# A change to a kernel

A Trainium2 kernel in Tile. Each change is traced through the code before it is run; then its result is given, and at the end why.

## The inputs

From the reference program:

~~~python
D_MODEL = 1024
BATCH = 1
SEQ = 512
DEPTH = 1
GRID_W = 64
CTX_LEN = 256
NA_HEADS = 8
NA_HEAD_DIM = 64
NA_WIDTH = NA_HEADS * NA_HEAD_DIM
NA_KH = 8
NA_KW = 16
NA_QB_W = 16
NA_KB_W = NA_QB_W + NA_KW
NA_NCB = GRID_W // NA_QB_W
HG_HEADS = 4
HG_DK = 128
HG_WIDTH = HG_HEADS * HG_DK
HG_CHUNK = 64
MIX_WIDTH = NA_WIDTH + HG_WIDTH
IN_COLS = 3 * NA_WIDTH + 5 * HG_WIDTH
PEER_HEADS = 8
PEER_NKEYS = 128
PEER_EXPERTS = PEER_NKEYS * PEER_NKEYS
PEER_TOPK = 16
PEER_DQ = 256
PEER_BLOCK = 128
N_MOD = 6
EPS = 1e-6
kernel_name = "hybrid_natten_hgrn2_peer_dit_layer"
_drawn_inputs = setup_inputs
def setup_inputs(seed: int = 0) -> dict:
    key = jax.random.key(seed)
    ks = jax.random.split(key, 18)
    def nrm(k, shape, scale):
        return jax.random.normal(k, shape, jnp.float32) * scale
    return {
        'x': nrm(ks[0], (BATCH, SEQ, D_MODEL), 1.0),
        'c': nrm(ks[1], (BATCH, D_MODEL), 1.0),
        'ctx': nrm(ks[2], (BATCH, CTX_LEN, D_MODEL), 1.0),
        'c_ctx': nrm(ks[3], (D_MODEL,), 1.0),
        'w_mod': nrm(ks[4], (DEPTH, D_MODEL, N_MOD * D_MODEL), 0.5 * D_MODEL ** -0.5),
        'b_mod': nrm(ks[5], (DEPTH, N_MOD * D_MODEL), 0.01),
        'norm1': 1.0 + nrm(ks[6], (DEPTH, D_MODEL), 0.05),
        'norm2': 1.0 + nrm(ks[7], (DEPTH, D_MODEL), 0.05),
        'w_in': nrm(ks[8], (DEPTH, D_MODEL, IN_COLS), D_MODEL ** -0.5),
        'w_out': nrm(ks[9], (DEPTH, MIX_WIDTH, D_MODEL), MIX_WIDTH ** -0.5),
        'na_rpb': nrm(ks[10], (DEPTH, NA_HEADS, 2 * NA_KH - 1, 2 * NA_KW - 1), 0.2),
        'hg_lb': nrm(ks[11], (DEPTH + 1, 2, HG_WIDTH), 1.0),
        'hg_norm': 1.0 + nrm(ks[12], (DEPTH, HG_WIDTH), 0.05),
        'peer_wq': nrm(ks[13], (DEPTH, D_MODEL, PEER_HEADS * PEER_DQ), D_MODEL ** -0.5),
        'peer_keys': nrm(ks[14], (DEPTH, PEER_HEADS, 2, PEER_NKEYS, PEER_DQ // 2), (PEER_DQ // 2) ** -0.5),
        'peer_u': nrm(ks[15], (DEPTH, PEER_EXPERTS, D_MODEL), D_MODEL ** -0.5),
        'peer_v': nrm(ks[16], (DEPTH, PEER_EXPERTS, D_MODEL), PEER_HEADS ** -0.5),
        'norm_f': 1.0 + nrm(ks[17], (D_MODEL,), 0.05),
    }
def setup_inputs(seed=0):
    import zlib
    import numpy as np
    out = dict(_drawn_inputs(seed))
    spreads = {}
    factors = {'ctx': 2.84,
     'b_mod': 5.42,
     'norm1': 5.128,
     'norm2': 18.254,
     'na_rpb': 8.0,
     'hg_lb': 5.21,
     'hg_norm': 6.628}
    for name, (base, spread) in spreads.items():
        noise = np.random.default_rng([zlib.crc32(name.encode()), seed]).standard_normal(out[name].shape)
        drawn = base * np.exp(spread * noise) if base else spread * noise
        out[name] = jnp.asarray(drawn.astype(out[name].dtype))
    for name, factor in factors.items():
        out[name] = (out[name] * factor).astype(out[name].dtype)
    return out
~~~

## The kernel

This version passes the check below. Parts that the changes do not touch are left out, as marked.

~~~python
import itertools
from contextlib import ExitStack
import numpy as np
import concourse.bass as bass
import concourse.tile as tile
from concourse import mybir
from concourse._compat import with_exitstack
from concourse.masks import make_identity
F32 = mybir.dt.float32
F32R = mybir.dt.float32r
F16 = mybir.dt.float16
U32 = mybir.dt.uint32
I32 = mybir.dt.int32
AF = mybir.ActivationFunctionType
ALU = mybir.AluOpType
AX = mybir.AxisListType
PSUM = bass.MemoryType.PSUM
P = 128
D = 1024
KT = D // P
T = 512
TC = 256
NT = T // P
GW = 64
ROWS = T // GW
NAH, NAD = 8, 64
HGH = 4
NL = 7
PH, NK, TOPK = 8, 128, 16
EPS = 1e-6
NEG = -1.0e30
UP = 2.0 ** 62
VBLOCKS = ((0, 1), (2, 3), (4, 5), (6, 7), (1, 4), (3, 6))
WINDOW = ((0, 1), (1, 4), (2, 5), (2, 3))
WTYPE = (0, 1, 1, 2)
def act_tables(tc, name):
    tc.keep_in_program_order(tc.nc.scalar.preload_act_table_set(name))
LN_EXP = "natural_log_exp_and_others"
def split(nc, hi, lo, src, hi_eng=None, lo_eng=None):
    if hi_eng is nc.scalar or hi_eng is None:
        nc.scalar.activation(out=hi, in_=src, func=AF.Copy)
    else:
        hi_eng.tensor_copy(out=hi, in_=src)
    (lo_eng or nc.vector).tensor_tensor(out=lo, in0=src, in1=hi.bitcast(F32), op=ALU.subtract)
def mm3(nc, out, lhs, rhs, n, start=True, stop=True):
    for k in range(n):
        (lh, ll), (rh, rl) = lhs(k), rhs(k)
        nc.tensor.matmul(out=out, lhsT=lh, rhs=rh, start=start and k == 0, stop=False)
        nc.tensor.matmul(out=out, lhsT=lh, rhs=rl, start=False, stop=False)
        nc.tensor.matmul(out=out, lhsT=ll, rhs=rh, start=False, stop=stop and k == n - 1)
def rstd_newton(nc, room, ss, n, eng):
    v, y, t = room
    nc.vector.tensor_scalar(out=v, in0=ss, scalar1=1.0 / n, scalar2=EPS, op0=ALU.mult, op1=ALU.add)
    nc.scalar.activation(out=t, in_=v, func=AF.Ln)
    nc.scalar.activation(out=y, in_=t, func=AF.Exp, scale=-0.5)
    eng.tensor_tensor(out=t, in0=y, in1=y, op=ALU.mult)
    eng.tensor_tensor(out=t, in0=t, in1=v, op=ALU.mult)
    nc.vector.tensor_scalar(out=t, in0=t, scalar1=-0.5, scalar2=1.5, op0=ALU.mult, op1=ALU.add)
    eng.tensor_tensor(out=y, in0=y, in1=t, op=ALU.mult)
    return y
@with_exitstack
def layer(ctx: ExitStack, tc: tile.TileContext, a: dict):
    nc = tc.nc
    const = ctx.enter_context(tc.tile_pool(name="const", bufs=1))
    ident = const.tile([P, P], F32, name="ident")
    make_identity(nc, ident)
    ones = const.tile([P, P], F32, name="ones")
    nc.vector.memset(ones, 1.0)
    cols = const.tile([P, a["cols"].shape[1]], F32, name="cols")
    nc.sync.dma_start(out=cols, in_=a["cols"])
    bmod = cols[:, 0:48]
    n1c, n2c, hgc = cols[:, 48:56], cols[:, 56:64], cols[:, 64:68]
    ccols = cols[:, 68:84].rearrange("p (k c) -> p k c", c=2)
    modx = const.tile([P, 48], F32, name="modx")
    modc = const.tile([P, 16], F32, name="modc")
    s1x = const.tile([P, KT], F32, name="s1x")
    s1c = const.tile([P, KT], F32, name="s1c")
    s2x = const.tile([P, KT], F32, name="s2x")
    proj_pool = tc.tile_pool(name="proj", bufs=1)
    proj = proj_pool.__enter__()
    ff = [proj.tile([P, 4, 512], F32, name=f"ff{d}") for d in range(2)]
    ffc = [proj.tile([P, 2, 512], F32, name=f"ffc{d}") for d in range(2)]
    vi = proj.tile([P, 4, 512], F32, name="vi")
    vic = proj.tile([P, 2, 512], F32, name="vic")
    kna = proj.tile([P, 4, T], F32, name="kna")
    knac = proj.tile([P, 4, TC], F32, name="knac")
    vna = proj.tile([P, 6, 512], F32, name="vna")
    vnac = proj.tile([P, 2, 512], F32, name="vnac")
    qh = proj.tile([P, 4, T], F32, name="qh")
    sg = proj.tile([P, 4, T], F32, name="sg")
    qna = proj.tile([P, 4, T], F32, name="qna")
    dram = ctx.enter_context(tc.tile_pool(name="dram", bufs=1, space=bass.MemoryType.DRAM))
    v_dram = dram.tile([T, 512], F32, name="v_dram")
    input_projection(tc, a, const, ident, ones, cols, bmod, n1c, hgc, ccols, modx, modc, s1x, s1c,
                     ff, ffc, vi, vic, kna, knac, vna, vnac, qh, sg, qna, v_dram)
    right = ExitStack()
    early = right.enter_context(tc.tile_pool(name="early", bufs=2, side="right", reuse_waits="tile"))
    mixp = right.enter_context(tc.tile_pool(name="mixp", bufs=1, side="right", reuse_waits="tile"))
    mix = mixp.tile([P, KT, T], F32, name="mix")
    mixers(tc, a, early, ident, ones, ff, ffc, vi, vic, kna, knac, vna, vnac, qh, sg, qna, mix)
    proj_pool.__exit__(None, None, None)
    h2p = ctx.enter_context(tc.tile_pool(name="h2p", bufs=1, reuse_waits="tile"))
    h2 = [h2p.tile([P, KT, T], F32R, name=f"h2{i}") for i in range(2)]
    hg = h2p.tile([P, D], F32, name="hg")
    xnat = dram.tile([T, D], F32, name="xnat")
    nc.vector.tensor_tensor(out=modx[:, 16:48], in0=modx[:, 16:48], in1=bmod[:, 16:48], op=ALU.add)
    nc.vector.scalar_tensor_tensor(out=s2x, in0=modx[:, 32:40], scalar=1.0, in1=n2c, op0=ALU.add, op1=ALU.mult)
    output_projection(tc, a, ident, ones, modx, s2x, mix, h2, hg, xnat)
    right.close()
    experts(tc, ctx, a, dram, ident, modx, h2, hg, xnat)
def pairs(n):
    return [(x, y) for x in range(n) for y in range(n // (x + 1))]
NEAR, NC_ = len(pairs(8)), len(pairs(TOPK))
WBLK = 32
REP = 4
GSCALE = 2.0 ** 14
ND = NT - 1
GRP = 4
NG = NK // GRP
TD = ND * P
class Retrieval:
    def __init__(self, tc, ctx, a):
        nc = self.nc = tc.nc
        self.tc, self.a = tc, a
        self.pool = lambda c, name, bufs, **kw: c.enter_context(tc.tile_pool(name=name, bufs=bufs, reuse_waits="tile", **kw))
        one = self.pool(ctx, "r1", 1)
        self.top = one.tile([P, NT, PH, TOPK], F32, name="top")
        self.ex = one.tile([P, NT, PH, TOPK], F32, name="ex")
    def top16(self, vals, ids, src):
        nc = self.nc
        rest = self.wk.tile([P, NK], F32, name="rest", bufs=2)[:, 0:src.shape[-1]]
        nc.vector.max(vals[:, 0:8], src)
        nc.vector.max_index(ids[:, 0:8], vals[:, 0:8], src)
        nc.vector.match_replace(rest, vals[:, 0:8], src, -3.0e38)
        nc.vector.max(vals[:, 8:16], rest)
        nc.vector.max_index(ids[:, 8:16], vals[:, 8:16], rest)
    def run(self, h2, step):
        nc, a = self.nc, self.a
        with ExitStack() as ctx:
            w = Weights(self.tc, ctx, a["wq"], WQB, 256)
            wk = self.wk = self.pool(ctx, "rwk", 1)
            ps = self.pool(ctx, "rps", 2, space=PSUM)
            at = wk.tile([P, NC_ + NEAR], F32, name="at")
            nc.scalar.dma_start(out=at, in_=a["at"])
            self.at_all = wk.tile([P, NC_, 8], F16, name="at_all")
            self.at_near = wk.tile([P, NEAR, 8], F16, name="at_near")
            for dst, sl in ((self.at_all, slice(0, NC_)), (self.at_near, slice(NC_, NC_ + NEAR))):
                nc.gpsimd.tensor_copy(out=dst, in_=at[:, sl][:, :, None].to_broadcast(list(dst.shape)))
            ranking = iter(())
            cols = []
            def load(p):
                if p < PH:
                    w.load(p, pin=p > 0)
                    cols.append([w.col(c) for c in range(2)])
            load(0)
            for p in range(PH):
                keys = wk.tile([P, 2, NK], F32, name="keys", bufs=2)
                nc.sync.dma_start(out=keys, in_=a["keys"][:, 2 * p:2 * p + 2])
                s = wk.tile([P, 2, NT, NK], F32, name="score", bufs=2)
                for c in range(2):
                    qp = ps.tile([P, T], F32, name="qp")
                    mm3(nc, qp, cols[p][c], lambda k: tuple(t[:, k] for t in h2), KT)
                    q = wk.tile([P, T], F32, name="q", bufs=2)
                    nc.scalar.activation(out=q, in_=qp, func=AF.Copy)
                    sp = ps.tile([P, NT, NK], F32, name="sp")
                    for m in range(NT):
                        nc.tensor.matmul(out=sp[:, m], lhsT=q[:, m * P:(m + 1) * P], rhs=keys[:, c], start=True, stop=True)
                    if c:
                        load(p + 1)
                    nc.scalar.activation(out=s[:, c], in_=sp, func=AF.Copy)
                if p < PH - 1:
                    step()
                if p % 2 == 0:
                    val = wk.tile([P, NT, 2, 2, TOPK], F32, name="val", bufs=2)
                    idx = wk.tile([P, NT, 2, 2, TOPK], U32, name="idx", bufs=2)
                for m in range(NT):
                    for c in range(2):
                        self.top16(val[:, m, p % 2, c], idx[:, m, p % 2, c], s[:, c, m])
                        next(ranking, None)
                if p % 2:
                    for _ in ranking:
                        pass
                    rows = lambda t: t.rearrange("p m h c k -> p (m h) c k")
                    ranking = self.rank(p - 1, rows(val), rows(idx))
            for _ in ranking:
                pass
    def add_pairs(self, eng, dst, src, n):
        x = at = 0
        while x < n:
            ny = n // (x + 1)
            nx = sum(1 for u in range(x, n) if n // (u + 1) == ny)
            shape = [P, src.shape[1], nx, ny]
            eng.tensor_tensor(out=dst[:, :, at:at + nx * ny].rearrange("p r (x y) -> p r x y", y=ny),
                              in0=src[:, :, 0, x:x + nx][:, :, :, None].to_broadcast(shape),
                              in1=src[:, :, 1, 0:ny][:, :, None, :].to_broadcast(shape), op=ALU.add)
            x, at = x + nx, at + nx * ny
    def rank(self, p, val, idx):
        nc, wk, R = self.nc, self.wk, 2 * NT
        idf = wk.tile([P, R, 2, TOPK], F32, name="idf")
        nc.gpsimd.tensor_scalar(out=idf[:, :, 0], in0=idx[:, :, 0], scalar1=float(NK), scalar2=None, op0=ALU.mult)
        nc.gpsimd.tensor_copy(out=idf[:, :, 1], in_=idx[:, :, 1])
        cand = wk.tile([P, R, NC_], F32, name="cand")
        cide = wk.tile([P, R, NC_], F32, name="cide")
        near = wk.tile([P, R, NEAR], F32, name="near")
        self.add_pairs(nc.vector, cand, val, TOPK)
        yield
        self.add_pairs(nc.gpsimd, near, idf, 8)
        self.add_pairs(nc.gpsimd, cide, idf, TOPK)
        pos = wk.tile([P, R, TOPK], U32, name="pos")
        posf = wk.tile([P, R, TOPK], F16, name="posf")
        sums = [0] * R
        for r in range(R):
            self.top16(self.top[:, r // 2, p + r % 2], pos[:, r], cand[:, r])
            if r % 2:
                yield
        nc.vector.tensor_copy(out=posf, in_=pos)
        late = None
        for r in range(0, R, 2):
            hits = []
            for k0, n, at, e in ((0, NEAR, self.at_near, near), (8, NC_, self.at_all, cide)):
                shape = [P, 2, n, 8]
                hot = wk.tile(shape, F16, name=f"hot{k0}")
                hit = wk.tile(shape, F32, name=f"hit{k0}", bufs=2)
                sl = slice(k0, k0 + 8)
                nc.vector.tensor_tensor(out=hot, in0=at[:, None].to_broadcast(shape),
                                        in1=posf[:, r:r + 2, sl][:, :, None, :].to_broadcast(shape), op=ALU.is_equal)
                eng = nc.vector if p == PH - 2 and (r // 2, k0) in LASTV else nc.gpsimd
                eng.tensor_tensor(out=hit, in0=hot, in1=e[:, r:r + 2][:, :, :, None].to_broadcast(shape), op=ALU.mult)
                hits.append((self.ex[:, r // 2, p:p + 2, sl], hit))
            yield
            for out, hit in late or ():
                nc.vector.tensor_reduce(out=out, in_=hit.rearrange("p h n k -> p h k n"), axis=AX.X, op=ALU.add)
            late = hits
        yield
        for out, hit in late:
            nc.vector.tensor_reduce(out=out, in_=hit.rearrange("p h n k -> p h k n"), axis=AX.X, op=ALU.add)
    def softmax(self, wk):
        nc = self.nc
        top = self.top.rearrange("p m h k -> p (m h) k")
        sm = wk.tile([P, NT * PH], F32, name="sm")
        bc = lambda t: t.to_broadcast([P, NT * PH, TOPK])
        mx = wk.tile([P, NT * PH], F32, name="mx")
        nc.vector.tensor_copy(out=mx, in_=top[:, :, 0])
        nc.vector.tensor_tensor(out=top, in0=top, in1=bc(mx[:, :, None]), op=ALU.subtract)
        nc.scalar.activation(out=top, in_=top, func=AF.Exp)
        nc.vector.tensor_reduce(out=sm, in_=top, axis=AX.X, op=ALU.add)
        nc.vector.reciprocal(out=sm, in_=sm)
        nc.vector.tensor_tensor(out=top, in0=top, in1=bc(sm[:, :, None]), op=ALU.mult)
    def slots(self, m, wk, ps, ident, eT, gw):
        nc = self.nc
        flat = lambda t: t[:, m].rearrange("p h k -> p (h k)")
        sl = slice(m * P, (m + 1) * P)
        eu, ru = (wk.tile([P, P], U32, name=n) for n in ("eu", "ru"))
        rc = wk.tile([P, 2, P], F32, name="rc")
        nc.vector.tensor_copy(out=eu, in_=flat(self.ex))
        t = ps.tile([P, 3, P], F32, name="et", bufs=1)
        for i, (op, imm) in enumerate(((ALU.logical_shift_right, 7), (ALU.bitwise_and, NK - 1))):
            nc.vector.tensor_scalar(out=ru, in0=eu, scalar1=imm, scalar2=None, op0=op)
            nc.vector.tensor_copy(out=rc[:, i], in_=ru)
            nc.tensor.transpose(out=t[:, i], in_=rc[:, i], identity=ident)
        nc.tensor.transpose(out=t[:, 2], in_=flat(self.top), identity=ident)
        times = lambda x: x[:, :, None].to_broadcast([P, P, REP])
        for i in range(2):
            nc.scalar.activation(out=eT[:, i, sl], in_=times(t[:, i]), func=AF.Copy)
        nc.scalar.activation(out=gw[:, 0, sl], in_=times(t[:, 2]), func=AF.Copy, scale=GSCALE)
        nc.vector.scalar_tensor_tensor(out=gw[:, 1, sl], in0=times(t[:, 2]), scalar=GSCALE, in1=gw[:, 0, sl], op0=ALU.mult, op1=ALU.subtract)
class Routing:
    NB, DB = 4, 8
    def __init__(self, tc, ctx, a, ps, eT, g, W):
        nc = self.nc = tc.nc
        pool = lambda name, bufs, **kw: ctx.enter_context(tc.tile_pool(name=name, bufs=bufs, reuse_waits="tile", **kw))
        self.wk, self.st, self.ps = pool("wwk", 3), pool("wst", 2), ps
        self.eT, self.g, self.W = eT, g, W
        raw = self.st.tile([P, NK, WBLK], F32, name="stage").rearrange("p i t -> p (i t)")[:, 0:NK]
        nc.scalar.dma_start(out=raw, in_=a["iota"])
        self.iota = self.wk.tile([P, self.DB, NK], F16, name="iota16", bufs=1)
        nc.vector.tensor_copy(out=self.iota, in_=raw[:, None].to_broadcast([P, self.DB, NK]))
    def block(self, b):
        nc, NB, DB = self.nc, self.NB, self.DB
        stage = self.st.tile([P, NK, WBLK], F32, name="stage")
        runs = lambda x: x.rearrange("p t (n r) -> p t n r", r=REP)
        for g in range(0, WBLK, DB):
            at = b * WBLK + g
            hot, hg = (self.wk.tile([P, 2, DB, NK], F16, name=n) for n in ("hot", "hg"))
            some = lambda x, i: x[:, i, at:at + DB][:, :, None].to_broadcast([P, DB, NK // REP, REP])
            for i in range(2):
                nc.vector.tensor_tensor(out=runs(hot[:, i]), in0=runs(self.iota), in1=some(self.eT, i), op=ALU.is_equal)
            for i in range(2):
                nc.vector.tensor_tensor(out=runs(hg[:, i]), in0=runs(hot[:, 0]), in1=some(self.g, i), op=ALU.mult)
            for h in range(0, DB, NB):
                o = self.ps.tile([P, NB, NK], F32, name="wo")
                for t in range(NB):
                    for i in range(2):
                        nc.tensor.matmul(out=o[:, t], lhsT=hot[:, 1, h + t], rhs=hg[:, i, h + t], start=(i == 0), stop=(i == 1))
                nc.scalar.activation(out=stage[:, :, g + h:g + h + NB].rearrange("p i t -> p t i"), in_=o, func=AF.Copy,
                                     scale=1.0 / GSCALE)
        nc.sync.dma_start(out=self.W[:, :, b].rearrange("g j x -> j g x"), in_=stage.rearrange("j (g i) t -> j g (i t)", i=GRP))
class Activations:
    def __init__(self, tc, ctx, a, h2, ring, ps, dram):
        self.dram, self.spill, self.keep = dram, {}, AHEAD - 2
        self.nc, self.a, self.h2, self.ring, self.ps, self.ub = tc.nc, a, h2, ring, ps, 3
        pool = lambda name, bufs: ctx.enter_context(tc.tile_pool(name=name, bufs=bufs, reuse_waits="tile"))
        self.raw, self.sp = pool("uraw", 2), pool("usp", UBUFS)
        self.done, self.n = {}, 0
        self.lo = [tc.nc.gpsimd]
    def fetch(self, q):
        if q in self.spill:
            t = self.done[q] = self.ring.tile([P, 2, TD], F32, name="act")
            self.nc.sync.dma_start(out=t, in_=self.spill[q])
    def step(self):
        nc, i = self.nc, self.n
        if i == NK:
            return
        self.n += 1
        q, r = divmod(i, 2)
        if r == 0:
            self.pair = self.raw.tile([P, 2, KT, P], F32, name="uraw")
            nc.sync.dma_start(out=self.pair, in_=self.a["uT"][q])
            self.act = self.ring.tile([P, 2, TD], F32, name="act")
        hi = self.sp.tile([P, KT, P], F32R, name="uhi")
        lo = self.sp.tile([P, KT, P], F32R, name="ulo")
        split(nc, hi, lo, self.pair[:, r], lo_eng=self.lo[i % len(self.lo)])
        o = self.ps.tile([P, TD], F32, name="ua", bufs=self.ub)
        hh, hl = (t[:, :, 0:TD] for t in self.h2)
        for k in range(KT):
            nc.tensor.matmul(out=o, lhsT=hi[:, k], rhs=hh[:, k], start=(k == 0), stop=False)
            nc.tensor.matmul(out=o, lhsT=hi[:, k], rhs=hl[:, k], start=False, stop=False)
        for k in range(KT):
            nc.tensor.matmul(out=o, lhsT=lo[:, k], rhs=hh[:, k], start=False, stop=(k == KT - 1))
        nc.scalar.activation(out=self.act[:, r], in_=o, func=AF.Gelu)
        if r == 0:
            return
        if q < self.keep:
            self.done[q] = self.act
            return
        d = self.spill[q] = self.dram.tile([P, 2, TD], F32, name=f"act_{q}")
        nc.scalar.dma_start(out=d, in_=self.act)
def gathered(tc, a, pool, gp, idx, weight, h, acc):
    nc = tc.nc
    dots = pool.tile([P, P], F32, name="dots")
    def rows(src, s):
        t = gp.tile([P, D], F32, name="rows")
        tc.keep_in_program_order(nc.gpsimd.indirect_dma_start(
            out=t[:], out_offset=None, in_=a[src], in_offset=bass.IndirectOffsetOnAxis(ap=idx[:, s:s + 1], axis=0)))
        return t
    def dot(t, s):
        tc.keep_in_program_order(nc.vector.tensor_tensor_reduce(
            out=t, in0=t, in1=h, op0=ALU.mult, op1=ALU.add, scale=1.0, scalar=0.0, accum_out=dots[:, s:s + 1]))
    def gelu(sl):
        tc.keep_in_program_order(nc.scalar.activation(out=dots[:, sl], in_=dots[:, sl], func=AF.Gelu))
        nc.vector.tensor_tensor(out=dots[:, sl], in0=dots[:, sl], in1=weight[:, sl], op=ALU.mult)
    def axpy(t, s):
        if s == 0:
            tc.keep_in_program_order(nc.vector.tensor_scalar(
                out=acc, in0=t, scalar1=dots[:, 0:1], scalar2=None, op0=ALU.mult))
        else:
            tc.keep_in_program_order(nc.vector.scalar_tensor_tensor(
                out=acc, in0=t, scalar=dots[:, s:s + 1], in1=acc, op0=ALU.mult, op1=ALU.add))
    queue = []
    for n in range(2 * P + GLAG):
        if n in (P // 2 + LATE, P + LATE):
            gelu(slice(n - LATE - P // 2, n - LATE))
        if len(queue) == GLAG or n >= 2 * P:
            use, t, s = queue.pop(0)
            use(t, s)
        if n < 2 * P:
            s = n % P
            queue.append((dot, rows("u", s), s) if n < P else (axpy, rows("v", s), s))
        yield
GLAG = 6
LATE = 6
LASTV = ((0, 0), (0, 8), (2, 0), (2, 8))
WQB = 8
AHEAD, UBUFS = 9, 3
RSTEPS, WSTEPS = 3, 3
GAPS = (4, 4)
GMIX, GEND = 3.5, 123
def experts(tc, ctx, a, dram, ident, modx, h2, hg, xnat):
    nc = tc.nc
    pool = lambda c, name, bufs, **kw: c.enter_context(tc.tile_pool(name=name, bufs=bufs, reuse_waits="tile", **kw))
    keep = pool(ctx, "pkeep", 1)
    ring = pool(ctx, "ring", AHEAD)
    wctx = ExitStack()
    ups = pool(wctx, "ups", 1, space=PSUM)
    gate_dram = dram.tile([1, D], F32, name="gate_dram")
    nc.sync.dma_start(out=gate_dram.rearrange("o (k p) -> p (o k)", p=P), in_=modx[:, 40:48])
    W = dram.tile([NG, NK, TD // WBLK, GRP * WBLK], F32, name="W")
    idx = keep.tile([P, P], I32, name="gidx")
    weight = keep.tile([P, P], F32, name="gweight")
    gacc = keep.tile([P, D], F32, name="gacc")
    uctx = ExitStack()
    up = Activations(tc, uctx, a, h2, ring, ups, dram)
    def steps(n):
        for _ in range(n):
            up.step()
    with ExitStack() as c2:
        c2.enter_context(tc.using_default_side("right"))
        ret = Retrieval(tc, c2, a)
        ret.run(h2, lambda: steps(RSTEPS))
        steps(GAPS[0])
        for g in range(2):
            sl = hg[:, g * 512:(g + 1) * 512]
            t = ups.tile([P, 4, P], F32, name="ut")
            for k in range(4):
                nc.tensor.transpose(out=t[:, k], in_=sl[:, k * P:(k + 1) * P], identity=ident)
            nc.scalar.activation(out=sl, in_=t.rearrange("p k d -> p (k d)"), func=AF.Copy)
        one = pool(c2, "w1", 1)
        eT = one.tile([P, 2, TD, REP], F16, name="eT")
        gw = one.tile([P, 2, TD, REP], F16, name="gw")
        ps = pool(c2, "wps", 2, space=PSUM)
        rt = Routing(tc, c2, a, ps, eT, gw, W)
        ret.softmax(one)
        for m in range(ND):
            ret.slots(m, one, ps, ident, eT, gw)
        nc.vector.tensor_copy(out=idx, in_=ret.ex[:, ND].rearrange("p h k -> p (h k)"))
        nc.gpsimd.tensor_copy(out=weight, in_=ret.top[:, ND].rearrange("p h k -> p (h k)"))
        for b in range(TD // WBLK):
            steps(WSTEPS)
            rt.block(b)
        steps(GAPS[1] + up.n % 2)
    wctx.close()
    up.ps = pool(ctx, "ups", 1, space=PSUM)
    up.ub = 2
    with ExitStack() as c2:
        c2.enter_context(tc.using_default_side("right"))
        vp = pool(c2, "vp", 2)
        gather = gathered(tc, a, keep, pool(c2, "grows", GLAG + 2), idx, weight, hg, gacc)
        def more(n):
            for _ in range(n):
                next(gather, None)
        vps = pool(c2, "vps", 1, space=PSUM)
        acc = [vps.tile([P, D], F32, name=f"acc{m}") for m in range(ND)]
        tail = None
        up.lo, up.keep = [nc.vector, nc.gpsimd], NK
        lead = 2 * (AHEAD - 1)
        plain = max(0, up.n - lead)
        rate = (2 * P + GLAG) / (plain + GMIX * (NK - lead - plain) + GEND - NK + lead)
        due = 0.0
        for q in range(AHEAD):
            up.fetch(q)
        for c in range(NK):
            g, i = divmod(c, GRP)
            if i == 0:
                w = vp.tile([P, TD // WBLK, GRP, WBLK], F32, name="w")
                nc.sync.dma_start(out=w.rearrange("j b i t -> j (b i t)"), in_=W[g].rearrange("j b x -> j (b x)"))
            if i % 2 == 0:
                q = c // 2
                up.fetch(q + AHEAD)
                raw = vp.tile([P, 2, D], F32, name="vraw")
                nc.sync.dma_start(out=raw, in_=a["vP"][q])
                wp = w[:, :, i:i + 2]
                rows = lambda t: t.rearrange("j i (b t) -> j b i t", t=WBLK)
                nc.gpsimd.tensor_tensor(out=wp, in0=wp, op=ALU.mult, in1=rows(up.done[q]))
                wh = vp.tile([P, 2, TD], F32R, name="wh")
                wl = vp.tile([P, 2, TD], F32R, name="wl")
                split(nc, rows(wh), rows(wl), wp)
                vs = []
            vh = vp.tile([P, D], F32R, name="vhi", bufs=3)
            vl = vp.tile([P, D], F32R, name="vlo", bufs=3)
            split(nc, vh, vl, raw[:, i % 2])
            vs.append((i % 2, vh, vl))
            mixed = up.n < min(NK, c + lead)
            due += rate * (GMIX if mixed else 1)
            more(int(due))
            due -= int(due)
            if mixed:
                up.step()
            last = c == NK - 1
            if c == NK - 2:
                continue
            for m in range(ND):
                sl = slice(m * P, (m + 1) * P)
                for r, vh, vl in vs:
                    for x, y in ((wh, vh), (wh, vl), (wl, vh)):
                        for d in range(2):
                            nc.tensor.matmul(out=acc[m][:, d * 512:(d + 1) * 512], lhsT=x[:, r, sl], rhs=y[:, d * 512:(d + 1) * 512],
                                             start=(c == 0 and y is vh and x is wh),
                                             stop=(last and r == 1 and x is wl))
            vs = []
            if up.n == NK and tail is None:
                uctx.close()
                tail = pool(uctx, "tail", 2, side="left")
                ends = final_rows(a, nc, tail, gate_dram)
                xs = [tail.tile([P, D], F32, name=f"tx{m}", bufs=1) for m in range(NT)]
                for m in range(NT):
                    nc.sync.dma_start(out=xs[m], in_=xnat[m * P:(m + 1) * P])
                act_tables(tc, LN_EXP)
        more(2 * P + GLAG)
        for m in (ND, *range(ND)):
            finish(nc, a, tail, ends, xs[m], gacc if m == ND else acc[m], m)
    uctx.close()
def final_rows(a, nc, pool, gate_dram):
    rows = [pool.tile([P, D], F32, name=n, bufs=1) for n in ("gate", "nf")]
    for t, src in zip(rows, (gate_dram, a["nf"])):
        nc.gpsimd.dma_start(out=t, in_=src.broadcast_to([P, D]))
    return rows
def finish(nc, a, pool, rows, x, acc, m):
    gate, nf = rows
    sq = pool.tile([P, D], F32, name="tsq")
    v, y, t = (pool.tile([P, 1], F32, name=n) for n in ("tv", "ty", "tt"))
    nc.vector.tensor_tensor(out=sq, in0=acc, in1=gate, op=ALU.mult)
    nc.vector.tensor_tensor(out=x, in0=x, in1=sq, op=ALU.add)
    nc.scalar.activation(out=sq, in_=x, func=AF.Square, accum_out=v)
    nc.vector.tensor_scalar(out=v, in0=v, scalar1=1.0 / D, scalar2=EPS, op0=ALU.mult, op1=ALU.add)
    nc.scalar.activation(out=t, in_=v, func=AF.Ln)
    nc.scalar.activation(out=y, in_=t, func=AF.Exp, scale=-0.5)
    nc.vector.tensor_tensor(out=t, in0=y, in1=y, op=ALU.mult)
    nc.vector.tensor_tensor(out=t, in0=t, in1=v, op=ALU.mult)
    nc.vector.tensor_scalar(out=t, in0=t, scalar1=-0.5, scalar2=1.5, op0=ALU.mult, op1=ALU.add)
    nc.vector.tensor_tensor(out=y, in0=y, in1=t, op=ALU.mult)
    nc.vector.scalar_tensor_tensor(out=x, in0=x, scalar=y, in1=nf, op0=ALU.mult, op1=ALU.mult)
    nc.sync.dma_start(out=a["out"][m * P:(m + 1) * P], in_=x)
class Weights:
    def __init__(self, tc, ctx, src, bufs, n=512):
        self.tc, self.nc, self.src, self.n = tc, tc.nc, src, n
        self.raw = ctx.enter_context(tc.tile_pool(name="wraw", bufs=2, reuse_waits="tile"))
        self.ring = ctx.enter_context(tc.tile_pool(name="wsp", bufs=bufs, reuse_waits="tile"))
    def load(self, b, pin=False, lo_eng=None):
        nc, self.pieces = self.nc, []
        lo_eng = lo_eng or nc.vector
        for q in range(4):
            raw = self.raw.tile([P, 2, self.n], F32, name="raw")
            nc.sync.dma_start(out=raw, in_=self.src[b, :, 2 * q:2 * q + 2])
            hi = self.ring.tile([P, 2, self.n], F32R, name="whi")
            lo = self.ring.tile([P, 2, self.n], F32R, name="wlo")
            copy = nc.scalar.activation(out=hi, in_=raw, func=AF.Copy)
            if pin:
                self.tc.keep_in_program_order(copy)
            lo_eng.tensor_tensor(out=lo, in0=raw, in1=hi.bitcast(F32), op=ALU.subtract)
            self.pieces.append((hi, lo))
        return self
    def col(self, ct):
        pieces = self.pieces
        return lambda k: tuple(t[:, k % 2, ct * P:(ct + 1) * P] for t in pieces[k // 2])
    def full(self):
        pieces = self.pieces
        return lambda k: tuple(t[:, k % 2] for t in pieces[k // 2])
def output_projection(tc, a, ident, ones, modx, s2x, mix, h2, hg, xnat):
    nc = tc.nc
    with ExitStack() as ctx:
        ctx.enter_context(tc.using_default_side("right"))
        w = Weights(tc, ctx, a["w_out"], 5)
        xp = ctx.enter_context(tc.tile_pool(name="xp2", bufs=1, reuse_waits="tile"))
        wk = ctx.enter_context(tc.tile_pool(name="owk", bufs=2, reuse_waits="tile"))
        ps = ctx.enter_context(tc.tile_pool(name="ops", bufs=3, space=PSUM, reuse_waits="tile"))
        xT = xp.tile([P, KT, T], F32, name="xT2")
        ss = ps.tile([P, T], F32, name="oss", bufs=1)
        ms = [xp.tile([P, KT, T], F32R, name=f"ms{i}") for i in range(2)]
        w.load(0)
        nc.sync.dma_start(out=xT, in_=a["xT"])
        for k in range(KT):
            split(nc, ms[0][:, k], ms[1][:, k], mix[:, k])
        for ct in range(KT):
            if ct == 4:
                w.load(1)
            o = ps.tile([P, T], F32, name="oo")
            mm3(nc, o, w.col(ct % 4), lambda k: tuple(t[:, k] for t in ms), KT)
            nc.vector.scalar_tensor_tensor(out=xT[:, ct], in0=o, scalar=modx[:, 16 + ct:17 + ct], in1=xT[:, ct],
                                           op0=ALU.mult, op1=ALU.add)
            sq = (xp if ct == 0 else wk).tile([P, T], F32, name="sq0" if ct == 0 else "sq")
# ... lines 561 to 567 left out
        y = rstd_newton(nc, [xp.tile([P, T], F32, name=f"rs{i}") for i in range(3)], ss, D, nc.vector)
        for m in range(NT):
            for g in range(2):
                t = ps.tile([P, 4, P], F32, name="ot", bufs=2)
                for k in range(4):
                    nc.tensor.transpose(out=t[:, k], in_=xT[:, 4 * g + k, m * P:(m + 1) * P], identity=ident)
                xn = wk.tile([P, 512], F32, name="xn")
                nc.scalar.activation(out=xn, in_=t.rearrange("p k d -> p (k d)"), func=AF.Copy)
                nc.scalar.dma_start(out=xnat[m * P:(m + 1) * P, g * 512:(g + 1) * 512], in_=xn)
        for k in range(KT):
            h = wk.tile([P, T], F32, name="h", bufs=4)
            (nc.gpsimd if k in HMUL else nc.vector).tensor_tensor(out=h, in0=xT[:, k], in1=y, op=ALU.mult)
            nc.scalar.activation(out=h, in_=h, func=AF.Identity, scale=s2x[:, k:k + 1], bias=modx[:, 24 + k:25 + k])
            split(nc, h2[0][:, k], h2[1][:, k], h, hi_eng=nc.scalar if k in HHI else nc.vector, lo_eng=nc.gpsimd if k in HLO else nc.vector)
            nc.gpsimd.tensor_copy(out=hg[:, k * P:(k + 1) * P], in_=h[:, T - P:])
HMUL, HHI, HLO = (4, 6), (2, 4, 6), (1, 3, 5)
def mixers(tc, a, wk0, ident, ones, ff, ffc, vi, vic, kna, knac, vna, vnac, qh, sg, qna, mix):
    nc = tc.nc
    with ExitStack() as ctx:
        ctx.enter_context(tc.using_default_side("right"))
        pool = lambda name, bufs, **kw: ctx.enter_context(tc.tile_pool(name=name, bufs=bufs, reuse_waits="tile", **kw))
        cst = pool("mcst", 1)
        wk = pool("mwk", 2)
        gp = pool("mpg", 3, space=PSUM)
        ps = pool("mps", 2, space=PSUM)
        tree = [cst.tile([P, (NL + 1) * P], F32R, name=f"tree{d}") for d in range(2)]
        after = [wk0.tile([P, P], F32R, name=f"after{d}", bufs=1) for d in range(2)]
        total = wk0.tile([P, 2], F32R, name="total", bufs=1)
        masks = cst.tile([P, 2 * NL, P // 2], U32, name="masks")
        amat = [cst.tile([P, HGH, P], F32, name=f"amat{c}") for c in range(4)]
        wmask = cst.tile([P, 3, 256], F32, name="wmask")
        nc.sync.dma_start(out=wmask, in_=a["wmask"])
        def window_bias(h):
            bias = wk.tile([P, 3, 256], F32, name="bias", bufs=1)
            nc.sync.dma_start(out=bias, in_=a["bias"][h])
            (nc.gpsimd if h else nc.vector).tensor_tensor(out=bias, in0=bias, in1=wmask, op=ALU.add)
            return bias
# ... lines 605 to 611 left out
        def log_f(f):
            t = wk0.tile([P, 512], F32, name="lft")
            g = wk0.tile([P, 512], F32, name="lfg")
            hi = wk0.tile([P, 512], F32R, name="lfh")
            lo = wk0.tile([P, 512], F32R, name="lfl")
            nc.vector.tensor_scalar(out=t, in0=f, scalar1=UP, scalar2=1.0, op0=ALU.mult, op1=ALU.min)
            nc.vector.tensor_scalar(out=g, in0=f, scalar1=1.0 / UP, scalar2=None, op0=ALU.max)
            nc.scalar.activation(out=t, in_=t, func=AF.Ln)
            nc.scalar.activation(out=g, in_=g, func=AF.Ln)
            nc.vector.tensor_tensor(out=g, in0=g, in1=t, op=ALU.add)
            split(nc, hi, lo, g, hi_eng=nc.vector, lo_eng=nc.vector)
            return hi, lo
        def decayed_keys(d, f, hi, lo):
            e = gp.tile([P, 512], F32, name="G")
            nc.tensor.matmul(out=e, lhsT=after[d], rhs=hi, start=True, stop=False)
            nc.tensor.matmul(out=e, lhsT=after[d], rhs=lo, start=False, stop=True)
            x = wk0.tile([P, 512], F32, name="kx", bufs=1)
            nc.scalar.activation(out=x, in_=e, func=AF.Exp)
            kd = wk0.tile([P, 512], F32, name="kd")
            nc.vector.scalar_tensor_tensor(out=kd, in0=f, scalar=1.0, in1=x, op0=ALU.subtract, op1=ALU.mult)
            return kd
        def new_state(d, kd, v, dec, old):
            u = gp.tile([P, HGH, P], F32, name="G")
# ... lines 635 to 637 left out
            s = wk0.tile([P, HGH, P], F32, name=f"state{d}")
# ... lines 639 to 645 left out
        def ctx_state(d, m, hi, lo, s):
            dec = None
            if s is not None:
                t = gp.tile([P, HGH, 2], F32, name="G")
                for h in range(HGH):
                    for i, x in enumerate((hi, lo)):
                        nc.tensor.matmul(out=t[:, h], lhsT=x[:, h * P:(h + 1) * P], rhs=total,
                                         start=(i == 0), stop=(i == 1))
                de = wk0.tile([P, HGH, 2], F32, name="de")
                nc.scalar.activation(out=de, in_=t, func=AF.Exp)
                dec = [de[:, h, 0:1] for h in range(HGH)]
            return new_state(d, decayed_keys(d, ffc[d][:, m], hi, lo), vic[:, m], dec, s)
        def hg_decays(d, c, hi, lo, first, last):
            f = ff[d][:, c]
            def k_transposed(src, bias):
                kp = gp.tile([P, HGH, P], F32, name="G")
                for h in range(HGH):
                    nc.tensor.transpose(out=kp[:, h], in_=src[:, h * P:(h + 1) * P], identity=ident)
                k = wk.tile([P, HGH, P], F32, name="kT", bufs=1)
                nc.scalar.activation(out=k, in_=kp, func=AF.Identity, scale=-1.0, bias=bias)
                return k
            q = qh[:, :, c * P:(c + 1) * P]
            if first:
                fs = wk0.tile([P, 512], F32, name="kx", bufs=1)
                nc.gpsimd.tensor_tensor(out=fs, in0=ff[0][:, c], in1=ff[1][:, c], op=ALU.add)
                k = k_transposed(fs, 2.0)
                g = gp.tile([P, HGH, P], F32, name="G")
# ... lines 673 to 676 left out
            qk = wk.tile([P, NL + 1, HGH, P], F32, name="qk")
            end = P - 1 if d == 0 else 0
            dec = wk.tile([P, HGH], F32, name="dec")
            for g in range(2):
                for h in range(HGH):
                    e = ps.tile([P, 512], F32, name="E")
# ... lines 683 to 697 left out
        def hg_levels(d, c, qk, levels):
            for l in levels:
                g = gp.tile([P, HGH, P], F32, name="G")
                for h in range(HGH):
                    nc.tensor.matmul(out=g[:, h], lhsT=qk[:, l, h], rhs=qk[:, l, h], start=True, stop=True)
                later = lambda t: t.rearrange("p h (b x t) -> p h b x t", x=2, t=1 << l)[:, :, :, 1 - d]
                mask = masks[:, d * NL + l].rearrange("p (b t) -> p b t", t=1 << l)[:, None]
                nc.vector.copy_predicated(later(amat[c]), mask.to_broadcast([P, HGH, 64 >> l, 1 << l]), later(g))
        def hg_read(d, c, state, qk, dec, kd, first):
            o = gp.tile([P, HGH, P], F32, name="G")
# ... lines 708 to 718 left out
        def hg_out(c):
            o = oacc[c].rearrange("p h t -> p (h t)")
            sq = wk0.tile([P, 512], F32, name="kx", bufs=1)
            nc.scalar.activation(out=sq, in_=o, func=AF.Square)
            ss = gp.tile([P, 512], F32, name="G")
            nc.tensor.matmul(out=ss, lhsT=ones, rhs=sq, start=True, stop=True)
            y = rstd_newton(nc, [wk0.tile([P, 512], F32, name=x) for x in ("lft", "lfg", "kd")], ss, P, nc.vector)
            nc.vector.tensor_tensor(out=y, in0=y, in1=o, op=ALU.mult)
            y = y.rearrange("p (h t) -> p h t", h=HGH)
            sl = slice(c * P, (c + 1) * P)
            nc.vector.tensor_tensor(out=mix[:, 4:8, sl], in0=y, in1=sg[:, :, sl], op=ALU.mult)
        def na_scores(h, cb):
# ... lines 731 to 736 left out
            s = ps.tile([P, 512], F32, name="S")
# ... lines 738 to 742 left out
            m = wk.tile([P, 1], F32, name="nm")
            z = wk.tile([P, 1], F32, name="nz")
            nc.vector.tensor_reduce(out=m, in_=s, axis=AX.X, op=ALU.max, negate=True)
            p = wk.tile([P, 512], F32, name="np")
            nc.scalar.activation(out=p, in_=s, func=AF.Exp, bias=m, accum_out=z)
            return h, cb, p, z
        def na_values(h, cb, p, z):
# ... lines 750 to 752 left out
            pt = ps.tile([P, 4, P], F32, name="T", bufs=1)
            for i in range(4):
                nc.tensor.transpose(out=pt[:, i], in_=p[:, i * P:(i + 1) * P], identity=ident)
            pT = wk.tile([P, 4, P], F32, name="npT")
            nc.scalar.activation(out=pT, in_=pt, func=AF.Copy)
            o = gp.tile([P, P], F32, name="G")
# ... lines 759 to 766 left out
        def na():
            if todo:
                pending.append(na_scores(*todo.pop(0)))
            if pending:
                na_values(*pending.pop(0))
# ... lines 772 to 796 left out
def input_projection(tc, a, const, ident, ones, cols, bmod, n1c, hgc, ccols, modx, modc, s1x, s1c,
                     ff, ffc, vi, vic, kna, knac, vna, vnac, qh, sg, qna, v_dram):
    nc = tc.nc
    with ExitStack() as ctx:
        ctx.enter_context(tc.using_default_side("right"))
        pool = lambda name, bufs, **kw: ctx.enter_context(tc.tile_pool(name=name, bufs=bufs, reuse_waits="tile", **kw))
        hc_p = pool("hc", 1)
        hc = [hc_p.tile([P, KT, TC], F32R, name=f"hc{i}") for i in range(2)]
# ... lines 805 to 807 left out
        hx = [hx_p.tile([P, KT, T], F32R, name=f"hx{i}") for i in range(2)]
        w = Weights(tc, ctx, a["w_in"], 5)
        pp = pool("pps", 5, space=PSUM, side="left")
        bank = lambda shape: pp.tile(shape, F32, name="pj")
# ... lines 812 to 817 left out
        sc = lbp.tile([P, KT, 2], F32, name="sc")
# ... lines 819 to 827 left out
        lb = lbp.tile([P, 2, 512], F32, name="lb")
        omlb = lbp.tile([P, 2, 512], F32, name="omlb")
        wms = itertools.cycle([t[:, i:i + 2] for t in (vi, *ff) for i in (0, 2)] + [vna[:, 4:6], *ffc])
        hs = itertools.cycle([vna[:, j] for j in range(4)])
        def mod_columns(g):
            mps = bank([2, 512])
            for h in range(4):
                wm = next(wms)
                nc.sync.dma_start(out=wm, in_=a["wmA"][g, :, 2 * h:2 * h + 2])
                for k in range(2):
                    nc.tensor.matmul(out=mps, lhsT=sc[:, 2 * h + k], rhs=wm[:, k],
                                     start=(h == 0 and k == 0), stop=(h == 3 and k == 1))
            mrow = ev.tile([P, 512], F32, name="ev")[0:2]
            nc.scalar.activation(out=mrow, in_=mps, func=AF.Copy)
            return mrow
        def mod_rows(j):
            wm = flat(next(wms))
            nc.sync.dma_start(out=wm, in_=a["wmB"][j - 4 * MODG])
            for out, t, md in ((flat(qna)[:, 0:D], crows[0], modx), (wm, crows[1], modc)):
                nc.vector.tensor_tensor_reduce(out=out, in0=wm, in1=t, op0=ALU.mult, op1=ALU.add, scale=1.0,
                                               scalar=0.0, accum_out=md[:, j:j + 1])
        def normalise(src, n):
            sums = [kna[:, 2, 0:n], kna[:, 3, 0:n]]
            for k in range(KT):
                i = k // 4
                sq = sums[i] if k % 4 == 0 else next(hs)[:, 0:n]
                nc.scalar.activation(out=sq, in_=src(k), func=AF.Square)
                if k % 4:
# ... lines 856 to 863 left out
        def hidden(src, n, s1, md, dst):
            for k in range(KT):
                h = next(hs)[:, 0:n]
                nc.scalar.activation(out=h, in_=src(k), func=AF.Identity,
                                     scale=s1[:, k:k + 1], bias=md[:, k:k + 1])
                split(nc, dst[0][:, k], dst[1][:, k], h, hi_eng=nc.vector, lo_eng=nc.vector if n == T else nc.gpsimd)
        mrows = [mod_columns(0)]
        norm = normalise(xT, T)
        next(norm)
        lower_bound(nc, lbp, bank, ident, cols[:, 84:100], lb, omlb)
        for j in range(4 * MODG, 16):
            mod_rows(j)
        next(norm, None)
        mrows.append(mod_columns(1))
        mrows.append(mod_columns(2))
        nc.sync.dma_start(out=flat(qna), in_=a["cT"])
        w.load(0, pin=True, lo_eng=nc.gpsimd)
        cn = normalise(cT, TC)
        next(cn)
        next(cn, None)
        mcol = bank([P, MODG * 4, 2])
        for j in range(4 * MODG):
# ... lines 886 to 893 left out
        def gates(b):
            for j in range(8 * b - 16, 8 * b - 8) if 2 <= b < 6 else ():
                wm = next(rows)
                tc.keep_in_program_order(nc.gpsimd.dma_start(out=wm, in_=a["wmB"][16 - 4 * MODG + j]))
                tc.keep_in_program_order(nc.vector.tensor_tensor_reduce(
                    out=wm, in0=wm, in1=crow, op0=ALU.mult, op1=ALU.add, scale=1.0, scalar=0.0,
                    accum_out=modx[:, 16 + j:17 + j]))
        def load(b):
            if b:
                w.load(b, pin=b == 1)
            gates(b - 1)
            return w
        def tok(hh, m):
            return lambda k: tuple(t[:, k, m * P:(m + 1) * P] for t in hh)
        def nat(w, k_outer=False):
            rhs = w.full()
            if k_outer:
                bs = [bank([P, 512]) for _ in range(4)]
                for k in range(KT):
                    for m in range(4):
                        mm3(nc, bs[m], lambda _: tok(hx, m)(k), lambda _: rhs(k), 1, k == 0, k == KT - 1)
                yield from enumerate(bs)
            for m in range(4 if k_outer else 0, 6):
                ps_ = bank([P, 512])
                mm3(nc, ps_, tok(hx, m) if m < 4 else tok(hc, m - 4), rhs, KT)
                yield m, ps_
        def tr(w):
            for ct in range(4):
                ps_ = bank([P, 512])
                mm3(nc, ps_, w.col(ct), lambda k: tuple(t[:, k] for t in hx), KT)
                yield ct, ps_
        for d in range(2):
            for m, ps_ in nat(load(d), d == 0):
                s = ev.tile([P, 512], F32, name="ev")
# ... lines 928 to 932 left out
        nc.gpsimd.tensor_copy(out=crow, in_=crows[0])
        rows = itertools.cycle([row0] + [flat(sg[:, 2 * j:2 * j + 2]) for j in range(2)])
        for m, ps_ in nat(load(2)):
            nc.scalar.activation(out=vi[:, m] if m < 4 else vic[:, m - 4], in_=ps_, func=AF.Copy)
        for ct, ps_ in tr(load(3)):
            s = ev.tile([P, 512], F32, name="ev")
# ... lines 939 to 941 left out
        for m in range(2):
            ps_ = bank([P, 512])
            mm3(nc, ps_, tok(hc, m), w4.full(), KT)
            kn = ev.tile([P, 512], F32, name="ev")
# ... lines 946 to 955 left out
        for m, ps_ in nat(load(5)):
# ... lines 957 to 959 left out
            vn = ev.tile([P, 512], F32, name="ev")
# ... lines 961 to 966 left out
        for ct, ps_ in tr(load(6)):
            s = ev.tile([P, 512], F32, name="ev")
# ... lines 969 to 976 left out
MODG = 3
def lower_bound(nc, pool, bank, ident, z, lb, omlb):
    t = [pool.tile([P, 8], F32, name=f"lb{i}") for i in range(5)]
# ... lines 980 to 995 left out
def hg_constants():
# ... lines 997 to 1000 left out
    for l in range(NL):
        mid = (x >> (l + 1) << (l + 1)) + (1 << l)
        right = x >= mid
        tree[0, :, l] = np.where(right, (j >= mid) & (j <= x), (j > x) & (j < mid))
        tree[1, :, l] = np.where(right, (j >= mid) & (j < x), (j >= x) & (j < mid))
        m = (j >> (l + 1) == x >> (l + 1)) & (j < mid) & right
        masks[l], masks[NL + l] = m[:, right[0]], m.T[:, ~right[0]]
    tree[0, :, NL], tree[1, :, NL] = j <= x, j >= x
    after = np.stack([j > x, j < x]).astype(np.float32)
    return tree.reshape(2, P, -1), after, np.ascontiguousarray(masks.transpose(1, 0, 2))
def window_bias(rpb):
    r, c = (v.reshape(P, 1) for v in np.divmod(np.arange(P), 16))
    bias, mask = [], []
    for qc0, w0, order in ((0, 0, (0, 1, 2, 3)), (16, 8, (1, 2, 0, 3)), (48, 32, (0, 1, 2, 3))):
        b, rk, ck = (v.reshape(1, 256) for v in np.unravel_index(np.arange(256), (4, 8, 8)))
        kc = w0 + np.array(order)[b] * 8 + ck
        qc = qc0 + c
        start = np.clip(qc - 8, 0, GW - 16)
        bias.append(rpb[:, rk - r + 7, np.clip(kc - qc + 15, 0, 30)])
        mask.append(np.where((kc >= start) & (kc < start + 16), 0.0, NEG))
    return np.ascontiguousarray(np.stack(bias, 2)), np.stack(mask, 1).astype(np.float32)
def layout(x, c, ctx, c_ctx, w_mod, b_mod, norm1, norm2, w_in, w_out, na_rpb, hg_lb, hg_norm,
# ... lines 1023 to 1038 left out
    o["wq"] = wtile(peer_wq[0], 256)
    o["keys"] = f(peer_keys[0].reshape(2 * PH, NK, P).transpose(2, 0, 1))
    o["iota"] = f(np.broadcast_to(np.arange(NK, dtype=np.float32), (P, NK)))
    far = pairs(TOPK)
    o["at"] = f(np.broadcast_to(np.array([*range(NC_), *(far.index(t) for t in pairs(8))], np.float32), (P, NC_ + NEAR)))
    o["uT"] = f(peer_u[0].reshape(NK // 2, 2, P, KT, P).transpose(0, 4, 1, 3, 2))
    o["vP"] = f(peer_v[0].reshape(NK // 2, 2, P, D).transpose(0, 2, 1, 3))
    o["u"] = f(peer_u[0])
    o["v"] = f(peer_v[0])
# ... lines 1048 to 1051 left out
def kernel(**inputs):
    import concourse.bacc as bacc
    from concourse.bass_utils import run_bass_kernel_spmd
    nc = bacc.Bacc("TRN2", target_bir_lowering=False, num_devices=1)
    arrays = layout(**{k: np.asarray(v) for k, v in inputs.items()})
    aps = {n: nc.dram_tensor(n, t.shape, mybir.dt.from_np(t.dtype), kind="ExternalInput").ap() for n, t in arrays.items()}
    aps["out"] = nc.dram_tensor("out", (T, D), F32, kind="ExternalOutput").ap()
    with tile.TileContext(nc) as tc:
        layer(tc, aps)
    r = run_bass_kernel_spmd(nc, [arrays], core_ids=[0])
    return r.results[0]["out"].reshape(1, T, D)
~~~

## The check

Each version is built for the chip and then run in the instruction-level simulator with its race detector on. The run must end, and the outputs must be finite and agree with the reference within bounds. A version can fail by a data race, a semaphore race, a deadlock, NaN or inf, wrong values, a read of memory that it has not written, or a refusal by the build. The simulator fills memory that was never written with NaN and refuses most reads of bytes that still belong to an earlier tile. Tile gives a tile its slot at its first write; tiles of one tag take their slots in the order in which the code first writes them, while other ready work may be reordered; a deadlock over slots is found when the kernel is built.

## Change 1, to the kernel above

~~~diff
--- before.py
+++ after.py
@@ -374,11 +374,13 @@
 AHEAD, UBUFS = 9, 3
 RSTEPS, WSTEPS = 3, 3
 GAPS = (4, 4)
+WGATHER = 3
 GMIX, GEND = 3.5, 123
 def experts(tc, ctx, a, dram, ident, modx, h2, hg, xnat):
     nc = tc.nc
     pool = lambda c, name, bufs, **kw: c.enter_context(tc.tile_pool(name=name, bufs=bufs, reuse_waits="tile", **kw))
     keep = pool(ctx, "pkeep", 1)
+    grows = pool(ctx, "grows", GLAG + 2)
     ring = pool(ctx, "ring", AHEAD)
     wctx = ExitStack()
     ups = pool(wctx, "ups", 1, space=PSUM)
@@ -393,6 +395,12 @@
     def steps(n):
         for _ in range(n):
             up.step()
+    gather = gathered(tc, a, keep, grows, idx, weight, hg, gacc)
+    slots = itertools.count()
+    def more(n):
+        for _ in range(n):
+            next(slots)
+            next(gather, None)
     with ExitStack() as c2:
         c2.enter_context(tc.using_default_side("right"))
         ret = Retrieval(tc, c2, a)
@@ -417,6 +425,8 @@
         for b in range(TD // WBLK):
             steps(WSTEPS)
             rt.block(b)
+            if b:
+                more(WGATHER)
         steps(GAPS[1] + up.n % 2)
     wctx.close()
     up.ps = pool(ctx, "ups", 1, space=PSUM)
@@ -424,17 +434,13 @@
     with ExitStack() as c2:
         c2.enter_context(tc.using_default_side("right"))
         vp = pool(c2, "vp", 2)
-        gather = gathered(tc, a, keep, pool(c2, "grows", GLAG + 2), idx, weight, hg, gacc)
-        def more(n):
-            for _ in range(n):
-                next(gather, None)
         vps = pool(c2, "vps", 1, space=PSUM)
         acc = [vps.tile([P, D], F32, name=f"acc{m}") for m in range(ND)]
         tail = None
         up.lo, up.keep = [nc.vector, nc.gpsimd], NK
         lead = 2 * (AHEAD - 1)
         plain = max(0, up.n - lead)
-        rate = (2 * P + GLAG) / (plain + GMIX * (NK - lead - plain) + GEND - NK + lead)
+        rate = (2 * P + GLAG - next(slots)) / (plain + GMIX * (NK - lead - plain) + GEND - NK + lead)
         due = 0.0
         for q in range(AHEAD):
             up.fetch(q)
~~~

### Trace

**Step 1. The hunks in order.**
- `WGATHER = 3` is a new constant.
- `grows = pool(ctx, "grows", GLAG + 2)` opens the row pool on the default left side, before `ring`. It has 8 slots for tag `rows`, each [P, D] F32.
- `gather`, `slots` and `more` are created before retrieval. Each `more` slot also counts in `slots`.
- In the routing loop, `if b: more(WGATHER)` puts gather slots between `rt.block` calls. They touch `rows`, `dots`, `idx` and `hg`.
- The old `gather`, its right-side `grows` pool and the old `more` are removed from the last phase.
- `rate` subtracts `next(slots)`.

**Step 2. Who writes the operands before the early gathers?** `gathered` is a generator, so creating it runs nothing, not even `dots = pool.tile(...)`. Its first body runs at b = 1. By then the code has written `nc.vector.tensor_copy(out=idx, in_=ret.ex[:, ND]...)`, and `weight` comes from `ret.top[:, ND]` after `ret.softmax(one)`. `hg` is rewritten by the two transpose and copy trips after `steps(GAPS[0])`, also earlier in trace order. Tile orders these reads after those writes as RAW dependences. The indirect DMA still uses GpSimd with an SBUF index column and an SBUF destination, which is its proper engine. This part closes.

**Step 3. The slot count.** TD // WBLK = 384 // 32 = 12 trips.
- b = 0 issues nothing.
- b = 1 issues n = 0, 1, 2: three gathers, with `queue` at length 3.
- b = 2 issues n = 3, 4, 5, so `queue` has 6 entries.
- b = 3 starts at n = 6: `len(queue) == GLAG`, so `dot` on s = 0 is traced, then row 6 is fetched.
- b = 11 ends at n = 32.

That makes 33 slots. `next(slots)` then returns 33, which is the number used. The numerator of `rate` becomes 2·128 + 6 − 33 = 229.

Is anything lost at the end? `more(2 * P + GLAG)` before `finish` drains whatever remains, and `next(gather, None)` tolerates exhaustion. The first `gelu` comes at n = P // 2 + LATE = 70, well inside the last phase, when dots 0..63 have been traced. The values match the old order.

**Step 4. Can the ring of rows block?** At most 6 rows are queued, and one use is traced before each new fetch, so at n = 8 the slot of row 0 is needed. Its `dot` was traced at n = 6. Eight slots against six in flight leave the release ahead of the reuse in program order. The `dot` is on Vector and depends only on its row, `hg`, `dots` and, through `keep_in_program_order`, Vector work traced before it. None of those waits for a later row, so no cycle appears.

**Step 5. What space does the left side now hold?** The pool used to be opened after the routing `c2` had closed, so it shared space with `wst`, `wwk` and the retrieval tiles. Now it lives beside them. Bytes per partition on the left during routing:
- `const`: ident 512 + ones 512 + cols at least 400 (`cols[:, 84:100]` is used) + modx 192 + modc 64 + three of 32 = 1776 at least.
- `h2p`: 2 × 8 × 512 × 4 = 32768, plus hg 4096, gives 36864.
- `pkeep`: 512 + 512 + 4096 + dots 512 = 5632.
- `grows`: 8 × 4096 = 32768.
- `ring`: 9 × 2 × 384 × 4 = 27648.
- `uraw`: 2 × 8192 = 16384.
- `usp`: 2 tags × 3 × 4096 = 24576.

The left sum is 145648. `proj` has exited, and `early` and `mixp` closed with `right.close()`, so they count nothing.

**Step 6. The right side during routing.**
- `r1`: top 2048 + ex 2048 = 4096.
- `w1`: eT 2 × 384 × 4 × 2 = 6144, gw 6144, sm and mx 256, eu and ru 1024, rc 1024, giving 14592.
- `wwk`: hot and hg are 2 × 8 × 128 × 2 = 4096 each, three slots each, 24576, plus iota16 2048, giving 26624.
- `wst`: 2 × 128 × 32 × 4 = 32768.

The right sum is 78080. Together with the left: 223728 bytes, or 218.5 KiB.

The Trainium skill's page "SBUF — State Buffer" gives 224 KiB active, of which about 208 KiB (212992 bytes) is usable after the 16 KiB descriptor scratch. The need exceeds that by 10736 bytes, before any padding.

**Step 7. Is 208 KiB really the limit here, or does 218.5 fit under 224?** The old last phase can be measured against it. Left without `grows` is 112880. Right `vp` holds w 2 × 6144, vraw 2 × 8192, wh and wl 4 × 3072, vhi and vlo 6 × 4096: 65536. `grows` adds 32768. The total is 211184, only 1808 bytes below 212992. The passing kernel therefore fits the 208 KiB figure closely, and nothing in the code shrinks the scratch. It also issues DMAs from GpSimd, which use that scratch.

**Step 8. Does retrieval also overflow?** Its right side holds r1 4096, `wraw` 2 × 2048, and `wsp` 8 × 2 × 2048 = 32768. `rwk` is as follows, with NC_ = 50 and NEAR = 20:
- at, at_all and at_near: 280 + 800 + 320 = 1400.
- keys 2048, score 8192, q 4096, rest 1024, val 2048, idx 2048: 19456.
- idf 1024, cand and cide 3200, near 640, pos 512, posf 256: 5632.
- hot and hit: 640 + 1600 + 2560 + 6400 = 11200.

`rwk` is 37688 and the right side 78648. With the left: 224296 bytes, over the limit by 11304. Before the change this phase needed 191528 and fitted. Both phases are too large now, and retrieval's pools come first.

**Step 9. Could the sides overlap in time?** `uctx` is entered before `c2` and closes only in the last phase, so `uraw` and `usp` stay live. `up.step()` runs inside both phases and reads `h2`. No left pool can be released, and no right pool listed is closed early, except `rwk` and the weights at the end of `run`, which step 6 already leaves out. `reuse_waits` concerns reuse of released space, not live pools.

**Step 10. PSUM.** The change adds no PSUM tile, and the last phase keeps `acc` at 3 × 2 banks plus `ua` with 2. That is 8 banks, as before.

**Step 11. Weighing.** The data flow, slot order and counts hold. The space does not: retrieval with the left pools wants about 219 KiB per partition against 208. That is independent of any schedule and should be met at build, before anything is simulated. The remaining doubt is whether the builder's limit is the full 224 KiB. The forecast is a refusal for lack of SBUF.

Verdict before the run: the build refuses it (chance of passing: 6 in 100).

### Result

The version was refused by the build.

~~~text
ValueError: Not enough space for pool "rwk" with 36.8125 kb per partition, max_allocated=0 in MemoryType.SB. There was 25.59375 kb per partition left
  Pool allocated at kernel.py:125
  line 1066, in kernel: layer(tc, aps)
~~~

## Trying a fix

Step 8 found it: with `grows` on the left, `rwk` wants 36.8125 kb where 25.59375 is left, 11488 bytes short. Step 6's routing phase is 10912 short on the same base. Three row slots of 4096 bytes cover both, so `GLAG` becomes 3.

~~~diff
--- before.py
+++ after.py
@@ -368,5 +368,5 @@
             queue.append((dot, rows("u", s), s) if n < P else (axpy, rows("v", s), s))
         yield
-GLAG = 6
+GLAG = 3
 LATE = 6
 LASTV = ((0, 0), (0, 8), (2, 0), (2, 8))
~~~

`grows` drops from eight slots to five and frees 12288 bytes, leaving 800 spare in retrieval and 1376 in routing, before any further padding. Three queued rows fit five slots. The `gelu` halves start at n = 70 and 134, after dots 63 and 127 are traced at 66 and 130. The arithmetic keeps its order and 33 early slots remain. The risk is a hidden ordering fault among the early gathers. Chance of passing: 85 in 100.

The patched version passed the check.

The run confirms that five slots of `rows` fit every phase and that the early gathers with a lag of three build and give right values in the simulator; the patched version was not run on a chip. The patch cures the fault for the check. It gives up lookahead, three queued rows where six stood. `grows` still opens before retrieval, which never uses it. Opening it after `ret.run` with all eight slots would relieve retrieval alone: by the count, routing would still be 10912 bytes short.

## Why change 1 failed

The deciding rule is the SBUF budget: all pools that are live together, on both sides, share what a partition has left after the descriptor scratch. The Trainium skill's page "SBUF — State Buffer" gives 224 − 16 = 208 KiB. Before the change, `grows` was opened only after the retrieval and routing pools had closed, so those phases never had to hold its rows.

On a chip. The build refuses this version, so no program exists and nothing reaches a chip.

The trace in hindsight. The forecast was right. Step 8 decided it, naming retrieval as the phase that overflows first. Its "`rwk` is 37688" is 8 bytes low: `at` is 280 bytes, likely padded to 288, which gives the pool 37696. Its "over the limit by 11304" should be 11488: those 8 bytes plus 176 by which the counted base or the limit is off. With the same 176, step 6's excess of 10736 is 10912 and step 7's margin of 1808 is 1632. The result settles the doubt in steps 7 and 11: the limit is about 208 KiB, not 224. Step 6's overflow in routing never showed in a message, since the build stopped earlier. By the count the patched version's five row slots close it too, with 1376 bytes spare.

To carry over. When a change opens a pool earlier so that work can overlap older phases, add up every live pool on both sides, in bytes against about 208 KiB, for each phase the pool now spans, including phases that never use it.
